# A change to a kernel

A Trainium2 kernel in raw Bass. Each change is traced through the code before it is run; then its result is given, and at the end why.

## The inputs

From the reference program:

~~~python
D_MODEL = 1024
BATCH = 1
SEQ = 256
DEPTH = 2
MEM_TOKENS = 256
HEAD_DIM = 64
MIX_WIDTH = D_MODEL
MEM_HEADS = 4
MEM_WIDTH = MEM_HEADS * HEAD_DIM
MAIN_WIDTH = MIX_WIDTH - MEM_WIDTH
S5_GROUP_DIM = 16
S5_GROUPS = MAIN_WIDTH // S5_GROUP_DIM
S5_STATE = 64
S5_DT_MIN = 0.001
S5_DT_MAX = 0.1
MOBA_HEADS = MAIN_WIDTH // HEAD_DIM
MOBA_KV_HEADS = 4
MOBA_GROUP = MOBA_HEADS // MOBA_KV_HEADS
KV_WIDTH = MOBA_KV_HEADS * HEAD_DIM
MOBA_BLOCK = 256
MOBA_TOP_BLOCKS = 3
MOBA_Q_CHUNK = 16
D_FF_DENSE = 256 * ((8 * D_MODEL // 3 + 255) // 256)
N_EXPERTS = 8
TOP_K = 2
D_FF_EXPERT = 7 * D_MODEL // 2
N_A_LAYERS = DEPTH // 2
RMS_EPS = 1e-6
NEG_INF = -1e30
kernel_name = "yoco_s5_moba_mem_moe_trunk"
~~~

The reference program's inputs, by name, type and shape:

~~~text
x: float32 [1, 256, 1024]
mem: float32 [1, 256, 1024]
l0_mix_norm: float32 [1024]
l0_w_in: float32 [1024, 1024]
l0_s5_lam_re: float32 [48, 64]
l0_s5_lam_im: float32 [48, 64]
l0_s5_log_dt: float32 [48]
l0_s5_b_re: float32 [48, 64, 16]
l0_s5_b_im: float32 [48, 64, 16]
l0_s5_c_re: float32 [48, 16, 64]
l0_s5_c_im: float32 [48, 16, 64]
l0_s5_d: float32 [768]
l0_s5_w_glu: float32 [768, 768]
l0_s5_b_glu: float32 [768]
l0_mem_norm: float32 [1024]
l0_w_mem_k: float32 [1024, 256]
l0_w_mem_v: float32 [1024, 256]
l0_mem_q_gain: float32 [64]
l0_mem_k_gain: float32 [64]
l0_w_out: float32 [1024, 1024]
l0_ffn_norm: float32 [1024]
l0_ffn_w_gate: float32 [1024, 2816]
l0_ffn_w_up: float32 [1024, 2816]
l0_ffn_w_down: float32 [2816, 1024]
kv_norm: float32 [1024]
kv_w_k: float32 [1024, 256]
kv_w_v: float32 [1024, 256]
kv_k_gain: float32 [64]
l1_mix_norm: float32 [1024]
l1_w_in: float32 [1024, 1024]
l1_moba_q_gain: float32 [64]
l1_mem_norm: float32 [1024]
l1_w_mem_k: float32 [1024, 256]
l1_w_mem_v: float32 [1024, 256]
l1_mem_q_gain: float32 [64]
l1_mem_k_gain: float32 [64]
l1_w_out: float32 [1024, 1024]
l1_ffn_norm: float32 [1024]
l1_moe_router: float32 [1024, 8]
l1_moe_w_gate: float32 [8, 1024, 3584]
l1_moe_w_up: float32 [8, 1024, 3584]
l1_moe_w_down: float32 [8, 3584, 1024]
~~~

## The kernel

This version passes the check below. Parts that the changes do not touch are left out, as marked.

~~~python
import math
import numpy as np
import concourse.bass as bass
from concourse import mybir
from contextlib import ExitStack
P = 128
T = 256
TM = T // P
D = 1024
KT = D // P
HD = 64
GROUPS, GDIM, NSTATE = 48, 16, 64
# ... lines 13 to 16 left out
NE, FFE = 8, 3584
CAP = 128
PASSES = -(-T // CAP)
NC_E = FFE // 512
EPS = 1e-6
SCALE = HD ** -0.5
NEG = -1e30
SLOT = 4096
# ... lines 25 to 31 stand in the diff
    fp, f32r, i32 = mybir.dt.float32, mybir.dt.float32r, mybir.dt.int32
    ALU, ACT, AX = mybir.AluOpType, mybir.ActivationFunctionType, mybir.AxisListType
    ctx = ExitStack()
    with ctx:
        ctx.enter_context(nc.allow_non_contiguous_dma(reason="short head gain vectors"))
        sems = {}
        def S(name):
            if name not in sems:
                sems[name] = ctx.enter_context(nc.semaphore(name))
            return sems[name]
        BASE, RING_END, END = -(-nc.sbuf_base // 64) * 64, NSLOT * SLOT, 53200
        ring = nc.alloc_sbuf_tensor_at("ring", [P, RING_END], fp, offset=BASE)
        work = nc.alloc_sbuf_tensor_at("work", [P, END - RING_END], fp, offset=BASE + 4 * RING_END)
        PS = [ctx.enter_context(nc.psum_tensor(f"bank{b}", [P, 512], fp)) for b in range(8)]
        def at(off, *shape, rows=P, row0=0):
            n = int(np.prod(shape))
            assert off >= RING_END or off + n <= RING_END
            v = ring[row0:row0 + rows, off:off + n] if off < RING_END else work[row0:row0 + rows, off - RING_END:off - RING_END + n]
            if len(shape) == 2:
                v = v.rearrange("p (a b) -> p a b", a=shape[0])
            if len(shape) == 3:
                v = v.rearrange("p (a b c) -> p a b c", a=shape[0], b=shape[1])
            return v
        def cut(off, end):
            cur = [off]
            def take(*shape, rows=P):
                n = int(np.prod(shape))
                v = at(cur[0], *shape, rows=rows)
                cur[0] += n
                assert cur[0] <= end, (cur[0], end)
                return v
            return take
        XS = at(28672, TM, D)
        HS0 = 30720
        HS = at(HS0, TM, D)
        HT0 = 32768
        HT = at(HT0, KT, T)
        CT0 = 34816
        CT = at(CT0, KT, T)
        A0, B0, C0 = 36864, 43008, 49152
        take_c = cut(C0, 53200)
# ... lines 73 to 75 left out
        iota = take_c(CAP)
# ... lines 77 to 89 left out
        ROUT = take_c(KT, NE)
        flag = take_c(1).bitcast(i32)
# ... lines 92 to 97 left out
        Ug = at(HT0, GROUPS, CHUNKS)
        VX = at(CT0, 2, PAIRS, CHUNKS)
        stp = at(HT0 + 1536, 2, 2, PAIRS)
        sq0 = at(CT0 + 1536, 512)
        CA = at(A0, 2, PAIRS, P)
        Wt = at(B0, 2, PAIRS, P)
        Kst = at(B0, PAIRS, P, rows=32)
        U4 = at(A0, STEPS, MAIN, rows=CHUNKS)
        U5 = at(A0, GROUPS, P, rows=CHUNKS, row0=CHUNKS)
        Ysb = at(B0, STEPS, PAIRS * GDIM, rows=64)
        Xbd = at(B0 + 3072, 2, PAIRS, 64)
        GT6 = at(32768, 6, T)
        misc = cut(8192, 12288)
# ... lines 111 to 116 left out
        tr = cut(18432, 24576)
# ... lines 118 to 124 left out
        assert 3000 + 1024 <= SLOT
        MEMR = at(CT0, TM, D)
        MT = [at(12288, KT, T), at(14336, KT, T)]
# ... lines 128 to 131 left out
        def hi_lo(name, off, *shape):
            return nc.alloc_sbuf_tensor_at(name, [P, *shape], f32r, offset=BASE + 4 * off)
        HTHL = hi_lo("ht_hl", HT0, 2, KT, T)
        FPART = hi_lo("fpart_hl", A0, NFP, 2, PART)
        HIDHL = hi_lo("hid_hl", B0, 2, 2, 4, T)
        SG0 = at(B0 + 4096, 4, T)
        HID0 = at(B0 + 5120, 4, T)
        PT1, KVR, VKV, kTkv = at(A0, 4, 2 * T), at(A0 + 2048, TM, 256), at(A0 + 2560, TM, 256), at(A0 + 3072, 4, T, rows=HD)
        TRI, ONES = at(A0 + 4096, P), at(A0 + 4224, P)
# ... lines 141 to 155 stand in the diff
        def mkrow(l, m):
            return MKR[:, 2 * l + m]
        M0_HEADS = [(h, kT[0][:, h], vM[0][:, :, h * HD:(h + 1) * HD], 6 + h // 2, h % 2) for h in range(4)]
        A1_HEADS = [(h, kTkv[:, h // 3], VKV[:, :, (h // 3) * HD:(h // 3 + 1) * HD], h // 2, h % 2) for h in range(12)] \
            + [(h, kT[1][:, h - 12], vM[1][:, :, (h - 12) * HD:(h - 11) * HD], h // 2, h % 2) for h in range(12, 16)]
        def cols(name, n0, n, kt=KT):
            return [(lambda s: s[:, 0:kt * n].rearrange("p (k n) -> p k n", k=kt),
                     w[name][:, n0:n0 + n].rearrange("(k p) n -> p k n", p=P))]
        def kv_pair(a, b):
            return [(lambda s: s[:, 0:2048].rearrange("p (k n) -> p k n", k=KT), w[a].rearrange("(k p) n -> p k n", p=P)),
                    (lambda s: s[:, 2048:4096].rearrange("p (k n) -> p k n", k=KT), w[b].rearrange("(k p) n -> p k n", p=P))]
        def rows_of(name, r0, r):
            return [(lambda s: s[:, 0:r // P * D].rearrange("p (k n) -> p k n", n=D),
                     w[name][r0:r0 + r, :].rearrange("(k p) n -> p k n", p=P))]
        FCH = [512] * 5 + [256]
# ... lines 171 to 185 left out
        def slot_of(n):
            return n % 2 if n < 6 else (n - 4) % NSLOT
        filled, need = [0] * NSLOT, []
# ... lines 189 to 191 left out
        items = [("g", 0), ("u", 0)]
        for c in range(1, NC_E):
            items += [("g", c), ("u", c), ("d", c - 1)]
        items += [("d", NC_E - 1)]
        NI = len(items)
        assert NI == 3 * NSLOT
        full = [S(f"slot_full{s}") for s in range(NSLOT)]
        def e_slot(q):
            return slot_of(NA + q)
        def e_need(q):
            s = e_slot(q)
            return filled[s] + 16 * (sum(e_slot(r) == s for r in range(q + 1)))
        bank_full = [S(f"bank_full{b}") for b in range(8)]
# ... lines 205 to 213 stand in the diff
                self.i, self.start = i, start
            def value(self, base, per):
                return self.i * per + (base - self.start * per)
            def count(self, name, k):
                pre, per = TALLY[name]
                return self.i * per + (pre + k)
            def weights(self, base):
                return self.i * (3 * 16) + base
        def unit(pe, key, b, turn=None):
# ... lines 223 to 229 left out
            return PS[b]
        def ready(ins, key):
            ins.then_inc(bank_full[units[key][0]], 1)
        def got(eng, key, turn=None):
            b, n = units[key]
            eng.wait_ge(bank_full[b], n + 1 if turn is None else turn.value(n + 1, PER[b]))
            return PS[b]
        def free(ins, key):
            ins.then_inc(bank_free[units[key][0]], 1)
# ... lines 239 to 250 stand in the diff
                got(eng, (key, "y", 1) if kind == "d" else (key, "gu", c, "gu".index(kind)), turn)
            else:
                eng.wait_ge(S("part_used"), turn.count("part_used", sum(r not in ends_bank for r in range(n + 1))))
        fparts, f_last = [], {}
        for name in NAMES:
            if name[0] in "gud" and name[1:].isdigit():
                c = int(name[1:])
                for j in range(KT * FCH[c] // PART):
# ... lines 259 to 270 left out
        def _(pe):
            mm = nc.tensor.matmul
            st = [0]
            def item(name):
                n = st[0]
                assert NAMES[n] == name, (NAMES[n], name)
                st[0] += 1
                pe.wait_ge(full[slot_of(n)], need[n])
                return at(slot_of(n) * SLOT, SLOT)
# ... lines 280 to 284 left out
            ready(transpose(p[:, 0:G_ROWS], grow, G_ROWS), "gT")
            for m in range(TM):
                pe.wait_ge(S(f"ld_x{m}"), 16)
            for q in range(4):
# ... lines 289 to 292 left out
                ready(last, ("xT0", q))
            def proj_half(name, src, tag, h, banks):
                s = item(name)
                for m in range(TM):
                    p = unit(pe, (tag, h, m), banks[2 * h + m])
                    for k in range(KT):
                        last = mm(p[:, :], lhsT=src[:, k, m * P:(m + 1) * P], rhs=s[:, k * 512:(k + 1) * 512],
                                  start=(k == 0), stop=(k == KT - 1))
                    ready(last, (tag, h, m))
# ... lines 302 to 310 left out
            for q in range(4):
# ... lines 312 to 315 left out
                ready(last, ("memT", q))
            for b, src, key in ((6, cm, "cm"), (7, pw, "pw")):
# ... lines 318 to 323 left out
                ready(last, "q_" + key)
            proj_half("win0b", HT, "win0", 1, (0, 1, 2, 3))
            pe.wait_ge(S("ld_c"), 64)
            for ri in range(2):
# ... lines 328 to 330 left out
                ready(last, ("cT", ri))
# ... lines 332 to 511 left out
            def three(p, xs, ws, start, stop, **kw):
                for q, (a, b) in enumerate(((0, 0), (1, 0), (0, 1))):
                    last = mm(p, lhsT=xs[a], rhs=ws[b], start=start and q == 0, stop=stop and q == 2, **kw)
                return last
            st[0] += len(f_last)
            for n, (kind, c, j) in enumerate(fparts):
# ... lines 518 to 520 left out
                if kind == "d" and j == 0:
                    pe.wait_ge(S("hid_lo"), c + 1)
                    if c == 0:
                        acc = [unit(pe, ("ffn", b), 4 + b) for b in range(4)]
                pe.wait_ge(S("f_lo"), n + 1)
                hl = FPART[:, n % NFP, 0], FPART[:, n % NFP, 1]
                if kind == "d":
                    for m in range(TM):
                        for b in range(2):
                            end = c == len(FCH) - 1 and j == nf - 1
# ... lines 531 to 534 left out
                else:
                    h, kpp = "gu".index(kind), PART // FCH[c]
                    for kk_ in range(kpp):
                        k = j * kpp + kk_
                        for f in range(nf):
                            o = kk_ * FCH[c] + f * P
                            last = three(hp[f][:, h * T:(h + 1) * T], [w_[:, o:o + P] for w_ in hl],
                                         [HTHL[:, x, k] for x in range(2)], h == 0 and k == 0, k == KT - 1,
                                         skip_group_check=True)
                            if h == 1 and k == KT - 1:
                                ready(last, ("h", c, f))
# ... lines 546 to 553 left out
            for m in range(TM):
# ... lines 555 to 557 left out
                ready(last, ("kvT", m))
# ... lines 559 to 561 left out
            for n in range(8):
# ... lines 563 to 567 left out
                ready(last, ("q1T", n))
# ... lines 569 to 590 left out
            for m in range(TM):
                for k in range(KT):
                    last = mm(p[:, m * NE:(m + 1) * NE], lhsT=HT[:, k, m * P:(m + 1) * P], rhs=ROUT[:, k],
                              start=(k == 0), stop=(k == KT - 1), skip_group_check=True)
            ready(last, "router")
# ... lines 596 to 598 left out
            for col, terms in ((0, ((TRI, 0),)), (1, ((ONES, 0), (TRI, 1))), (2, ((ONES, 0), (ONES, 1)))):
                for q, (mat, m) in enumerate(terms):
                    last = mm(p[:, col * NE:(col + 1) * NE], lhsT=mat, rhs=SEL[:, m],
                              start=(q == 0), stop=(q == len(terms) - 1), skip_group_check=True)
            ready(last, "place")
            y_base = [0, 0]
            def gather(turn, key):
                for b in range(2):
                    p = unit(pe, (key, "xg", b), 7 - b, turn)
                    for kk_ in range(4):
                        k = 4 * b + kk_
                        for m in range(TM):
                            last = mm(p[:, kk_ * CAP:(kk_ + 1) * CAP], lhsT=HS[:, m, k * P:(k + 1) * P],
                                      rhs=PICK[:, m], start=(kk_ == 0 and m == 0), stop=(m == TM - 1),
                                      skip_group_check=True)
                    ready(last, (key, "xg", b))
            def scatter(turn, key, bt, n, m):
                if n == 0 and m == 0:
                    for b in range(2):
                        pe.wait_ge(bank_free[4 + b], uses[4 + b] if bt is None else bt.value(y_base[b], 1))
                p = unit(pe, (key, "sc", n, m), 7, bt)
                ready(mm(p[:, :], lhsT=GATE[0:CAP, m * P:(m + 1) * P], rhs=YR[0:CAP, n * 512:(n + 1) * 512],
# ... lines 621 to 632 stand in the diff
                    for f in range(4):
                        last = transpose(p[:, f * CAP:(f + 1) * CAP], HID[0:CAP, f * P:(f + 1) * P], CAP)
                    ready(last, (key, "aT", c))
# ... lines 636 to 663 stand in the diff
                    if n in SC_AT:
                        scatter(turn, key, turn, *SC_AT[n])
                    if n in FLIP_AT:
                        flip(FLIP_AT[n])
                    if n == GT_AT:
                        pe.wait_ge(S("pgate"), turn.count("pgate", 1))
                        p2 = unit(pe, (key, "gt"), 7, turn)
                        for m in range(TM):
                            last = transpose(p2[0:CAP, m * P:(m + 1) * P], PG[:, m])
                        ready(last, (key, "gt"))
                    if n == XG_AT:
                        pe.wait_ge(S("pick"), turn.count("pick", 1))
                        gather(turn, key)
            pe.wait_ge(S("pick"), 1)
            pe.wait_ge(S("rows_f1"), TM)
            gather(None, "first")
            def passes(key, first, end):
                base = list(uses)
                y_base[:] = uses[4:6]
                with pe.Fori(first, end) as i:
                    expert(Turn(i, first), key)
                for b in range(8):
                    assert uses[b] - base[b] == PER[b], (b, uses[b] - base[b])
                    uses[b] = base[b] + PER[b] * (end - first)
                for n, m in SC_AT.values():
                    scatter(Turn(end, first), (key, "end"), None, n, m)
            passes("main", 0, NE)
            pe.wait_ge(S("flag"), 1)
            over = pe.value_load(flag[0:1, 0:1], min_val=0, max_val=1)
            with pe.If(over > 0):
                pe.wait_ge(S("gate_zero"), 1)
                passes("over", NE, PASSES * NE)
        @block.sync
        def _(sp):
            def used(n):
                if NAMES[n] in f_last:
                    f_free(sp, f_last[NAMES[n]])
                else:
# ... lines 702 to 708 stand in the diff
            for m in range(TM):
                sp.dma_start(XS[:, m], w["x"][0, m * P:(m + 1) * P, :]).then_inc(S(f"ld_x{m}"), 16)
            sp.wait_ge(S("ld_gains"), 16 * 8)
            def load(dst, src, sem):
                sp.dma_start(dst, src).then_inc(S(sem), 16)
            for n in range(NA):
# ... lines 715 to 718 left out
                else:
                    if n >= 6:
                        got(sp, ("yT", 2))
# ... lines 722 to 726 left out
                if n == 1:
                    for m in range(TM):
                        sp.dma_start(MEMR[:, m], w["mem"][0, m * P:(m + 1) * P, :]).then_inc(S(f"ld_mem{m}"), 16)
# ... lines 730 to 740 left out
                if NAMES[n] == "memkv1":
                    for h in range(2):
                        for m in range(TM):
                            read_out(sp, ("win0", h, m))
                    for s in range(STEPS):
                        for m in range(TM):
                            sp.dma_start(U4[m * 16:(m + 1) * 16, s], HS[s:P:STEPS, m, 0:MAIN]).then_inc(S(f"u_step{s}"), 16)
                if NAMES[n] == "glub":
                    sp.wait_ge(S("kst_d"), 1)
                    sp.wait_ge(S("tm_zero"), 1)
                    Tv = Tm.rearrange("p (g j) c -> p g j c", g=2)
                    for s in range(STEPS):
                        for g2 in range(2):
                            sp.dma_start(Tv[s * GDIM:(s + 1) * GDIM, g2, :, s * GDIM:P],
                                          Kst[g2 * GDIM:(g2 + 1) * GDIM, :, 0:P - s * GDIM]).then_inc(S("tm"), 16)
            def load_expert(e, q):
                kind, c = items[q]
                slot = at(e_slot(q) * SLOT, SLOT)
                if kind == "d":
                    src = w["l1_moe_w_down"][bass.ds(e, 1), c * 512:(c + 1) * 512, :].rearrange("e (k p) n -> p (e k) n", p=P)
                    sp.dma_start(slot.rearrange("p (k n) -> p k n", n=D), src).then_inc(full[e_slot(q)], 16)
                else:
                    src = w["l1_moe_w_gate" if kind == "g" else "l1_moe_w_up"][bass.ds(e, 1), :, c * 512:(c + 1) * 512] \
                        .rearrange("e (k p) n -> p (e k) n", p=P)
                    sp.dma_start(slot.rearrange("p (k n) -> p k n", n=512), src).then_inc(full[e_slot(q)], 16)
            EARLY = 2
            for q in range(NSLOT):
                used(max(n for n in range(NA) if slot_of(n) == e_slot(q)))
                load_expert(0, q)
            def rest(turn, i, key):
                for q in range(NSLOT, NI):
                    e_used(turn, q - NSLOT, key)
                    load_expert(i % NE, q)
            def first_items(turn, i, lo, hi, key):
                for q in range(lo, hi):
                    e_used(turn, NI - NSLOT + q, key)
                    load_expert((i + 1) % NE, q)
            def passes(key, first, end):
                with sp.Fori(first, end - 1) as i:
                    rest(Turn(i, first), i, key)
                    first_items(Turn(i, first), i, 0, NSLOT, key)
                rest(Turn(end - 1, first), end - 1, key)
                first_items(Turn(end - 1, first), end - 1, 0, EARLY, key)
            passes("main", 0, NE)
            sp.wait_ge(S("flag"), 1)
            over = sp.value_load(flag[0:1, 0:1], min_val=0, max_val=1)
            with sp.If(over > 0):
                first_items(Turn(NE - 1, 0), NE - 1, EARLY, NSLOT, "main")
                passes("over", NE, PASSES * NE)
            sp.wait_ge(S("x_final"), 1)
            sp.dma_start(out[0].rearrange("(m p) n -> p m n", p=P), XS).then_inc(S("stored"), 16)
            sp.wait_ge(S("stored"), 16)
        @block.gpsimd
        def _(pool):
# ... lines 795 to 800 left out
            g.iota(iota, pattern=[[1, CAP]], base=0, channel_multiplier=0, allow_small_or_imprecise_dtypes=True).then_inc(S("iota"), 1)
# ... lines 802 to 810 left out
            root("x0", 2, ss[:, 2:4], rs[:, 2:4], D)
            root("mem", 2, ss[:, 0:2], rs[:, 0:2], D)
# ... lines 813 to 825 left out
            complex_sums(Wt, "w", 0, (ALU.subtract, ALU.add))
# ... lines 827 to 835 left out
            complex_sums(CA, "ca", 12, (ALU.add, ALU.subtract))
# ... lines 837 to 845 left out
            root("f0", 2, ss[:, 0:2], rs[:, 0:2], D)
            root("kv", 2, ss[:, 2:4], rs[:, 2:4], D)
# ... lines 848 to 851 left out
            g.affine_select(out=TRI, in_=TRI, compare_op=ALU.is_gt, fill=0.0, base=0,
                            pattern=[[1, P]], channel_multiplier=-1).then_inc(S("tri"), 1)
            g.affine_select(out=MSK, in_=MSK, compare_op=ALU.is_ge, fill=NEG, base=0,
                            pattern=[[-1, P]], channel_multiplier=1).then_inc(S("tri"), 1)
# ... lines 856 to 878 stand in the diff
            def load(dst, src, sem):
                act.dma_start(dst, src).then_inc(S(sem), 16)
            load(lam_r.rearrange("j (g p) -> j g p", g=2), w["l0_s5_lam_re"].rearrange("(g j) p -> j g p", g=2), "ld_lam")
            load(lam_i.rearrange("j (g p) -> j g p", g=2), w["l0_s5_lam_im"].rearrange("(g j) p -> j g p", g=2), "ld_lam")
# ... lines 883 to 887 left out
            def square(src, tag, col, ld=None):
                for m in range(TM):
                    if ld:
                        act.wait_ge(S(f"{ld}{m}"), 16)
                    ac((at(12288, TM, D) if src is MEMR else HS)[:, m], src[:, m], ACT.Square,
                       accum_out=ss[:, col + m:col + m + 1]).then_inc(S("ss_" + tag), 1)
            def scale_rows(src, tag, col, done):
                act.wait_ge(S("rs_" + tag), 1)
                for m in range(TM):
                    ac(HS[:, m], src[:, m], ACT.Copy, scale=rs[:, col + m:col + m + 1]).then_inc(S(done), 1)
# ... lines 898 to 907 left out
            free(ac(gT, p[:, 0:G_ROWS], ACT.Copy), "gT")
            read_out(act, "gT")
            def gains_out(key, q, outs):
                p = got(act, (key, q))
                for dst, row in outs:
                    for a in range(2):
                        k = 2 * q + a
                        last = ac(dst[:, k], p[:, a * T:(a + 1) * T], ACT.Copy, scale=gT[:, row + k:row + k + 1])
                free(last, (key, q))
# ... lines 917 to 919 left out
            def kv_out(tag, col, rows, vals):
                for m in range(TM):
                    p = got(act, (tag, m))
                    ac(rows(m), p[:, 0:256], ACT.Copy, scale=rs[:, col + m:col + m + 1])
                    free(ac(vals(m), p[:, 256:512], ACT.Copy, scale=rs[:, col + m:col + m + 1]), (tag, m))
            act.wait_ge(S("rs_mem"), 1)
            act.wait_ge(S("rs_x0"), 1)
            def win0_out(h):
                for m in range(TM):
                    p = got(act, ("win0", h, m))
                    free(ac(HS[:, m, h * 512:(h + 1) * 512], p[:, :], ACT.Copy, scale=rs[:, 2 + m:3 + m]), ("win0", h, m))
# ... lines 931 to 934 left out
            for ri in range(2):
                p = got(act, ("cT", ri))
                free(ac(cT[:, ri], p[:, 0:PAIRS * GDIM], ACT.Copy, scale=1.0 if ri == 0 else -1.0), ("cT", ri))
            for s in range(0, STEPS, 2):
                act.wait_ge(S(f"u_step{s}"), 32)
                ac(U5[:, :, s * GDIM:(s + 1) * GDIM], U4[:, s].rearrange("p (g i) -> p g i", i=GDIM), ACT.Copy).then_inc(S("u5_act"), 1)
            kv_out("mkv0", 0, lambda m: mkrow(0, m), lambda m: vM[0][:, m])
            for n in range(3):
                p = got(act, ("Ug", n))
                free(ac(Ug[:, n * 16:(n + 1) * 16], p[:, :].rearrange("p (a c) -> p a c", a=16), ACT.Copy), ("Ug", n))
            kv_out("mkv1", 0, lambda m: mkrow(1, m), lambda m: vM[1][:, m])
            for n in range(12):
                p = got(act, ("Bm", n))
                ri, jq = n // 6, n % 6
                free(ac(Bm[:, ri, jq * 4:jq * 4 + 4], p[:, :].rearrange("p (a c) -> p a c", a=4), ACT.Copy), ("Bm", n))
            for n in range(3):
# ... lines 951 to 953 left out
                free(ac(dst, src, ACT.Copy), ("V", n))
            for jq in range(6):
                p = got(act, ("K", jq))
                free(ac(Kst[:, jq * 4:jq * 4 + 4], p[0:32, :].rearrange("p (a c) -> p a c", a=4), ACT.Copy), ("K", jq))
# ... lines 958 to 968 left out
            for g2 in range(2):
                ac(Xbd[g2 * 64:(g2 + 1) * 64, 1, :, g2 * 32 + 1:g2 * 32 + 32], VX[g2 * 64:(g2 + 1) * 64, 1, :, 0:31],
                   ACT.Copy).then_inc(S("xbd"), 1)
# ... lines 972 to 995 left out
            for n in range(1, 6, 2):
                p = got(act, ("Y", n))
                free(ac(Ysb[:, :, n * 64:(n + 1) * 64].rearrange("p k (a o) -> p k a o", a=4),
                        p[0:64, :].rearrange("p (a k o) -> p k a o", a=4, k=STEPS), ACT.Copy), ("Y", n))
            for n in range(3):
# ... lines 1001 to 1004 left out
                free(last, ("yT", n))
            for n in range(6):
# ... lines 1007 to 1009 left out
                free(ac(SIG[:, n % 2], p[:, 0:T], ACT.Sigmoid, bias=gT[:, G_BGLU + n:G_BGLU + n + 1]), ("glu", n))
# ... lines 1011 to 1021 left out
            def f_hi(n):
                kind, c, j = fparts[n]
                it = NAMES.index(f"{kind}{c}")
                if j == 0:
                    act.wait_ge(full[slot_of(it)], need[it])
                if n >= NFP:
                    f_free(act, n - NFP)
                ac(FPART[:, n % NFP, 0], at(slot_of(it) * SLOT + j * PART, PART), ACT.Copy).then_inc(S("f_hi"), 1)
# ... lines 1030 to 1036 left out
            for q in range(4):
                p = got(act, ("Tf0", q))
                for a in range(2):
                    k = 2 * q + a
                    last = ac(HTHL[:, 0, k], p[:, a * T:(a + 1) * T], ACT.Copy, scale=gT[:, G_FFN0 + k:G_FFN0 + k + 1])
                last.then_inc(S("ht_hi"), 1)
            for n in range(NFP, len(fparts) + NFP):
                if n < len(fparts):
                    f_hi(n)
                kind, c, j = fparts[n - NFP + 1] if n - NFP + 1 < len(fparts) else ("", 0, 0)
                if n - NFP + 1 in f_bank and kind == "u":
# ... lines 1048 to 1050 left out
                if n - NFP in f_bank and fparts[n - NFP][0] == "u":
# ... lines 1052 to 1055 left out
                    ac(HIDHL[:, c % 2, 0, 0:nf], HID0[:, 0:nf], ACT.Copy).then_inc(S("hid_hi"), 1)
# ... lines 1057 to 1060 left out
            for h in range(2):
                for m in range(TM):
                    p = got(act, ("win1", h, m))
                    free(ac(HS[:, m, h * 512:(h + 1) * 512], p[:, :], ACT.Copy, scale=rs[:, 2 + m:3 + m]), ("win1", h, m))
            for m in range(TM):
                p = got(act, ("kvT", m))
                free(ac(kTkv[:, :, m * P:(m + 1) * P], p[0:HD, :].rearrange("p (h t) -> p h t", h=4), ACT.Copy,
                        scale=gp[:, 2:3]), ("kvT", m))
            for n in range(1, 8, 2):
                p = got(act, ("q1T", n))
                free(ac(QT1[:, (n // 2) * 4:(n // 2) * 4 + 4, (n % 2) * P:(n % 2 + 1) * P],
                        p[0:HD, :].rearrange("p (h t) -> p h t", h=4), ACT.Copy), ("q1T", n))
# ... lines 1073 to 1075 left out
            for n in range(ng):
                pt_out("a1", n, PT1, lambda h: h < 12)
                if n + 2 < ng:
                    softmax("a1", n + 2, PB1, lambda h: h < 12, A1_HEADS)
# ... lines 1080 to 1092 stand in the diff
                    for a in range(4):
                        k = 4 * b + a
                        last = ac(XG[:, 0, k], p[:, a * CAP:(a + 1) * CAP], ACT.Copy, scale=gT[:, G_FFN1 + k:G_FFN1 + k + 1])
                    last.then_inc(S("hi_small"), 1)
# ... lines 1097 to 1113 stand in the diff
                    if k == XG_AT:
                        xg_out(turn, key)
                    if k == NPT - 1:
# ... lines 1117 to 1125 stand in the diff
            passes("main", 0, NE)
            act.wait_ge(S("flag"), 1)
            over = act.value_load(flag[0:1, 0:1], min_val=0, max_val=1)
            with act.If(over > 0):
                passes("over", NE, PASSES * NE)
        @block.vector
        def _(dve):
# ... lines 1133 to 1179 left out
            link(tt(t1, t1, t2, ALU.subtract))
            link(tt(fi, t1, zi, ALU.mult))
            def cmul(dr, di, ar, ai_, br, bi, n):
# ... lines 1183 to 1186 left out
                link(tt(dr, w0, w1, ALU.subtract))
# ... lines 1188 to 1319 left out
            def residual(keys):
                for h, m, key in keys:
                    p = got(dve, key)
                    x = XS[:, m, h * 512:(h + 1) * 512]
                    free(tt(x, x, p[:, :], ALU.add), key)
            def cols_out(tag, outs):
                for q in (0, 2):
# ... lines 1327 to 1331 left out
                    free(last, ("T" + tag, q))
            def f_lo(n):
                kind, c, j = fparts[n]
                it = NAMES.index(f"{kind}{c}")
                dve.wait_ge(S("f_hi"), n + 1)
                tt(FPART[:, n % NFP, 1], at(slot_of(it) * SLOT + j * PART, PART), FPART[:, n % NFP, 0].bitcast(fp),
                   ALU.subtract).then_inc(S("f_lo"), 1)
# ... lines 1339 to 1341 left out
            for q in range(4):
                dve.wait_ge(S("ht_hi"), q + 1)
                p = PS[units[("Tf0", q)][0]]
                for a in range(2):
                    k = 2 * q + a
                    last = v.scalar_tensor_tensor(HTHL[:, 1, k], p[:, a * T:(a + 1) * T], gT[:, G_FFN0 + k:G_FFN0 + k + 1],
                                                  HTHL[:, 0, k].bitcast(fp), ALU.mult, ALU.subtract)
                free(last, ("Tf0", q))
            n_sg = 0
            for n in range(NFP, len(fparts) + NFP):
                if n < len(fparts):
                    f_lo(n)
                if n - NFP + 1 in f_bank and n - NFP + 1 < len(fparts) and fparts[n - NFP + 1][0] == "u":
# ... lines 1355 to 1357 left out
                    for f in range(FCH[c] // P):
                        n_sg += 1
                        dve.wait_ge(S("sg0"), n_sg)
                        free(tt(HID0[:, f], SG0[:, f], PS[units[("h", c, f)][0]][:, T:2 * T], ALU.mult), ("h", c, f))
                if n - NFP in f_bank and fparts[n - NFP][0] == "u":
# ... lines 1363 to 1365 left out
                    tt(HIDHL[:, c % 2, 1, 0:nf], HID0[:, 0:nf], HIDHL[:, c % 2, 0, 0:nf].bitcast(fp),
                       ALU.subtract).then_inc(S("hid_lo"), 1)
# ... lines 1368 to 1376 left out
            for n in range(0, 8, 2):
                p = got(dve, ("q1T", n))
                free(v.tensor_copy(QT1[:, (n // 2) * 4:(n // 2) * 4 + 4, (n % 2) * P:(n % 2 + 1) * P],
# ... lines 1380 to 1396 left out
            v.memset(GATE, 0.0)
            link(v.memset(LOWER, 0.0))
            for e in range(1, NE):
                last = v.memset(LOWER[:, e, 0:e], 1.0)
# ... lines 1401 to 1406 stand in the diff
                last = tsc(LG[:, m], p[:, m * NE:(m + 1) * NE], rs[:, m:m + 1], None, ALU.mult)
            free(last, "router")
            read_out(dve, "router")
            for m in range(TM):
                me = LG[:, m].unsqueeze(2).to_broadcast([P, NE, NE])
                ot = LG[:, m].unsqueeze(1).to_broadcast([P, NE, NE])
# ... lines 1413 to 1418 left out
            link(v.tensor_reduce(out=vt[:, 0:2], in_=LG, axis=AX.X, op=ALU.max))
            tt(LG, LG, vt[:, 0:2].unsqueeze(2).to_broadcast([P, TM, NE]), ALU.subtract).then_inc(S("rt_d"), 1)
            dve.wait_ge(S("rt_e"), 1)
            link(tt(EX, EX, SEL, ALU.mult))
            link(v.tensor_reduce(out=vt[:, 2:4], in_=EX, axis=AX.X, op=ALU.add))
            link(v.reciprocal(vt[:, 4:6], vt[:, 2:4]))
            for r in range(PASSES):
                last = tt(GW[:, :, r * NE:(r + 1) * NE], EX, vt[:, 4:6].unsqueeze(2).to_broadcast([P, TM, NE]), ALU.mult)
            link(last)
            p = got(dve, "place")
            link(tsc(POS0, p[:, 0:TM * NE].rearrange("p (m e) -> p m e", m=TM), 1.0, None, ALU.add))
            link(tt(POS0, POS0, SEL, ALU.mult))
            link(v.memset(POS, -1.0))
            for r in range(PASSES):
                last = tsc(POS[:, :, r * NE:(r + 1) * NE], POS0, -1.0 - CAP * r, None, ALU.add)
            link(last)
            free(v.tensor_reduce(out=vt[:, 6:7], in_=p[:, 2 * NE:3 * NE], axis=AX.X, op=ALU.max), "place")
            read_out(dve, "place")
            tsc(flag, vt[:, 6:7], CAP + 0.5, None, ALU.is_gt).then_inc(S("flag"), 1)
            def pick(i):
# ... lines 1439 to 1449 stand in the diff
                    p = PS[7 - b]
                    for a in range(4):
                        k = 4 * b + a
                        last = v.scalar_tensor_tensor(XG[:, 1, k], p[:, a * CAP:(a + 1) * CAP], gT[:, G_FFN1 + k:G_FFN1 + k + 1],
                                                      XG[:, 0, k].bitcast(fp), ALU.mult, ALU.subtract)
                    free(last, (key, "xg", b))
            def x_add(turn, key, bt, n, m):
                p = got(dve, (key, "sc", n, m), bt)
                x = XS[:, m, n * 512:(n + 1) * 512]
                free(tt(x, x, p[:, :], ALU.add), (key, "sc", n, m))
# ... lines 1460 to 1471 stand in the diff
                    if k in SC_AT:
# ... lines 1473 to 1486 stand in the diff
                    if k == NPT - 1:
                        p = got(dve, (key, "y", 0), turn)
# ... lines 1489 to 1499 stand in the diff
                for n, m in SC_AT.values():
                    x_add(Turn(end, first), (key, "end"), None, n, m)
            passes("main", 0, NE)
            dve.wait_ge(S("flag"), 1)
            over = dve.value_load(flag[0:1, 0:1], min_val=0, max_val=1)
            with dve.If(over > 0):
                v.memset(GATE, 0.0).then_inc(S("gate_zero"), 1)
                passes("over", NE, PASSES * NE)
            v.memset(vt[:, 8:9], 0.0).then_inc(S("x_final"), 1)
# ... lines 1509 to 1514 left out
def kernel(**inputs):
# ... lines 1516 to 1521 left out
    for name in _INS:
        a = _np.ascontiguousarray(inputs[name])
        arrays["in_" + name] = a
        w[name] = nc.dram_tensor("in_" + name, a.shape, _mybir.dt.from_np(a.dtype), kind="ExternalInput").ap()
    out = nc.dram_tensor("out_x", (1, T, D), _mybir.dt.float32, kind="ExternalOutput").ap()
# ... lines 1527 to 1529 left out
~~~

## The check

Each version is built for the chip and then run in the instruction-level simulator with its race detector on. The run must end, and the outputs must be finite and agree with the reference within bounds. A version can fail by a data race, a semaphore race, a deadlock, NaN or inf, wrong values, a read of memory that it has not written, or a refusal by the build. The simulator fills memory that was never written with NaN and refuses most reads of bytes that still belong to an earlier tile.

## Change 1, to the kernel above

~~~diff
--- before.py
+++ after.py
@@ -25,7 +25,8 @@
 NSLOT = 7
 PART = SLOT // 4
 NFP = 3
-NPART = 6
+HALF = SLOT // 2
+NH = 6
 G_MIX0, G_MEM0, G_FFN0, G_KV, G_MIX1, G_MEM1, G_FFN1, G_BGLU = (8 * n for n in range(8))
 G_ROWS = 8 * 7 + 6
 def trunk(nc, w, out):
@@ -141,15 +142,21 @@
         MSK = at(A0 + 5120, P)
         QT1, PB1 = at(B0, 16, T, rows=HD), at(B0 + 4096, 4, 2 * T)
         sq1 = at(B0 + 4096, 2 * D)
-        PART_HL = hi_lo("part_hl", HT0, NPART, 2, PART)
+        HI = hi_lo("w_hi", HT0, NH, HALF)
+        LO = [hi_lo(f"w_lo{n}", n * SLOT, SLOT) for n in range(NSLOT)]
         XG = hi_lo("xg_hl", C0, 2, KT, CAP)
-        AT = hi_lo("at_hl", C0 + 2 * KT * CAP, 2, 4, CAP)
-        mo = cut(HT0 + NPART * 2 * PART, B0 + 6144)
+        AT0 = hi_lo("at0_hl", C0 + 2 * KT * CAP, 2, 4, CAP)
+        mo0 = HT0 + NH * HALF
+        mo = cut(mo0, B0 + 6144)
         PICK, PG, HID, YR, GATE, SG1 = mo(TM, CAP), mo(TM, CAP), mo(512), mo(D), mo(T), mo(512)
+        POS, GW = mo(TM, PASSES * NE + 1), mo(TM, PASSES * NE)
+        vt = mo(14)
+        AT1 = hi_lo("at1_hl", mo0 + 2896, 2, 4, CAP)
         LG, SEL, RNK, EX, POS0 = (mo(TM, NE) for _ in range(5))
         CMP, CMP2, LOWER = mo(NE, NE), mo(NE, NE), mo(NE, NE)
-        POS, GW = mo(TM, PASSES * NE + 1), mo(TM, PASSES * NE)
-        vt = mo(16)
+        AT = (AT0, AT1)
+        def w_hi(n):
+            return HI[:, (n + 1) % NH]
         def q_scale(tag, h):
             return hrs[:, 16:24].rearrange("p (m h) -> p m h", m=TM)[:, :, h] if tag == "m0" else \
                 hrs[:, 8:40].rearrange("p (m h) -> p m h", m=TM)[:, :, h]
@@ -205,9 +212,10 @@
         bank_free = [S(f"bank_free{b}") for b in range(8)]
         uses, units = [0] * 8, {}
         PER = [4, 4, 3, 3, 1, 1, NC_E + 1, 6]
-        NPT = 4 * NI
-        ends_bank = {4 * q + 3: items[q] for q in range(NI) if items[q][0] != "d" or items[q][1] == NC_E - 1}
-        TALLY = {"pick": (1, 1), "pgate": (0, 1), "hi": (0, NPT), "lo_dve": (0, 3 * NI), "lo_pool": (0, NI),
+        NPT = 2 * NI
+        assert NPT % NH == 0
+        ends_bank = {2 * q + 1: items[q] for q in range(NI) if items[q][0] != "d" or items[q][1] == NC_E - 1}
+        TALLY = {"pick": (1, 1), "pgate": (0, 1), "hi": (0, NPT), "lo": (0, NPT),
                  "part_used": (0, NPT - len(ends_bank)), "hi_small": (2, NC_E + 2)}
         class Turn:
             def __init__(self, i, start):
@@ -239,12 +247,12 @@
         def read_out(eng, key, turn=None):
             b, n = units[key]
             eng.wait_ge(bank_free[b], n + 1 if turn is None else turn.value(n + 1, PER[b]))
-        FLIP_AT = {4 * items.index(("g", c + 1)): c for c in range(NC_E - 1)}
-        FLIP_AT[4 * items.index(("d", NC_E - 2)) + 3] = NC_E - 1
-        SC_AT = {8 + 2 * r: (r // TM, r % TM) for r in range(2 * TM)}
-        GT_AT = 4 * items.index(("g", 3)) + 1
-        XG_AT = 4 * items.index(("d", NC_E - 2)) + 3
-        LEAD = 3
+        FLIP_AT = {2 * items.index(("g", c + 1)): c for c in range(NC_E - 1)}
+        FLIP_AT[2 * items.index(("d", NC_E - 2))] = NC_E - 1
+        SC_AT = {4 + r: (r // TM, r % TM) for r in range(2 * TM)}
+        GT_AT = 2 * items.index(("g", 3))
+        XG_AT = 2 * items.index(("d", NC_E - 2)) + 1
+        LEAD = NH - 1
         def part_free(eng, n, turn, key):
             if n in ends_bank:
                 kind, c = ends_bank[n]
@@ -621,12 +629,8 @@
                          start=True, stop=True), (key, "sc", n, m))
             def expert(turn, key):
                 def part(n):
-                    q, j = n // 4, n % 4
-                    if j < 3:
-                        pe.wait_ge(S("lo_dve"), turn.count("lo_dve", 3 * q + j + 1))
-                    else:
-                        pe.wait_ge(S("lo_pool"), turn.count("lo_pool", q + 1))
-                    return PART_HL[:, n % NPART, 0], PART_HL[:, n % NPART, 1]
+                    pe.wait_ge(S("lo"), turn.count("lo", n + 1))
+                    return w_hi(n), LO[e_slot(n // 2)][:, n % 2 * HALF:(n % 2 + 1) * HALF]
                 def flip(c):
                     read_out(pe, (key, "gu", c, 1), turn)
                     p = unit(pe, (key, "aT", c), 6, turn)
@@ -636,28 +640,30 @@
                 for b in range(2):
                     pe.wait_ge(bank_free[6 + b], turn.value(uses[6 + b], PER[6 + b]))
                 for n in range(NPT):
-                    (kind, c), j = items[n // 4], n % 4
+                    (kind, c), j = items[n // 2], n % 2
                     if kind == "d":
                         if j == 0:
                             read_out(pe, (key, "aT", c), turn)
                             if c == 0:
                                 acc = [unit(pe, (key, "y", b), 4 + b, turn) for b in range(2)]
                         hl = part(n)
-                        for b in range(2):
-                            last = three(acc[b][0:CAP, :], (AT[:, 0, j], AT[:, 1, j]),
-                                         [w_[:, b * 512:(b + 1) * 512] for w_ in hl],
-                                         c == 0 and j == 0, c == NC_E - 1 and j == 3)
-                            if c == NC_E - 1 and j == 3:
-                                ready(last, (key, "y", b))
+                        for f in (2 * j, 2 * j + 1):
+                            for b in range(2):
+                                o = f % 2 * D + b * 512
+                                last = three(acc[b][0:CAP, :], (AT[c % 2][:, 0, f], AT[c % 2][:, 1, f]),
+                                             [w_[:, o:o + 512] for w_ in hl],
+                                             c == 0 and f == 0, c == NC_E - 1 and f == 3)
+                                if c == NC_E - 1 and f == 3:
+                                    ready(last, (key, "y", b))
                     else:
                         if j == 0:
                             p = unit(pe, (key, "gu", c, "gu".index(kind)), 2 * (c % 2) + "gu".index(kind), turn)
                         hl = part(n)
-                        for a in range(2):
-                            k = 2 * j + a
+                        for a in range(4):
+                            k = 4 * j + a
                             last = three(p[0:CAP, :], (XG[:, 0, k], XG[:, 1, k]),
                                          [w_[:, a * 512:(a + 1) * 512] for w_ in hl], k == 0, k == KT - 1)
-                        if j == 3:
+                        if j == 1:
                             ready(last, (key, "gu", c, "gu".index(kind)))
                     if n not in ends_bank:
                         last.then_inc(S("part_used"), 1)
@@ -702,7 +708,7 @@
                     b, use = item_done[NAMES[n]]
                     sp.wait_ge(bank_full[b], use + 1)
             def e_used(turn, q, key):
-                part_free(sp, 4 * q + 3, turn, key)
+                part_free(sp, 2 * q + 1, turn, key)
             def load_static(n):
                 for dst, src in stream[n][1]:
                     sp.dma_start(dst(at(slot_of(n) * SLOT, SLOT)), src).then_inc(full[slot_of(n)], 16)
@@ -856,23 +862,6 @@
             root("kvh", 1, hss[:, 0:8], hrs[:, 0:8], HD)
             root("q1", 1, hss[:, 8:40], hrs[:, 8:40], HD)
             root("f1", 2, ss[:, 0:2], rs[:, 0:2], D)
-            def lo(turn, q):
-                n = 4 * q + 3
-                pool.wait_ge(S("hi"), turn.count("hi", n + 1))
-                b = n % NPART
-                g.tensor_tensor(PART_HL[:, b, 1], at(e_slot(q) * SLOT + 3 * PART, PART), PART_HL[:, b, 0].bitcast(fp),
-                                ALU.subtract).then_inc(S("lo_pool"), 1)
-            lo(Turn(0, 0), 0)
-            def passes(first, end):
-                with pool.Fori(first, end) as i:
-                    for q in range(1, NI):
-                        lo(Turn(i, first), q)
-                    lo(Turn(i + 1, first), 0)
-            passes(0, NE)
-            pool.wait_ge(S("flag"), 1)
-            over = pool.value_load(flag[0:1, 0:1], min_val=0, max_val=1)
-            with pool.If(over > 0):
-                passes(NE, PASSES * NE)
         @block.scalar
         def _(act):
             ac = nc.scalar.activation
@@ -1080,13 +1069,15 @@
             norm("f1", 0, [("wout1", h, m) for h in range(2) for m in range(TM)], rows=False)
             cols_out("f1", [(HT, G_FFN1)])
             scale_rows(XS, "f1", 0, "rows_f1")
+            def hi(n, q_turn):
+                q, j = n // 2, n % 2
+                if j == 0:
+                    act.wait_ge(full[e_slot(q)], q_turn.weights(e_need(q)))
+                ac(w_hi(n), at(e_slot(q) * SLOT + j * HALF, HALF), ACT.Copy).then_inc(S("hi"), 1)
+            for n in range(3):
+                hi(n, Turn(0, 0))
             act.wait_ge(S("rt_d"), 1)
             ac(EX, LG, ACT.Exp).then_inc(S("rt_e"), 1)
-            def hi(turn, n, q_turn):
-                q, j = n // 4, n % 4
-                if j == 0:
-                    act.wait_ge(full[e_slot(q)], q_turn.weights(e_need(q)))
-                ac(PART_HL[:, n % NPART, 0], at(e_slot(q) * SLOT + j * PART, PART), ACT.Copy).then_inc(S("hi"), 1)
             def xg_out(turn, key):
                 for b in range(2):
                     p = got(act, (key, "xg", b), turn)
@@ -1097,17 +1088,17 @@
             def expert(turn, key):
                 later = Turn(turn.i + 1, turn.start)
                 for s in range(NPT):
-                    n = s + NPART
+                    n = s + NH
                     part_free(act, s, turn, key)
-                    hi(turn, n % NPT, turn if n < NPT else later)
+                    hi(n % NPT, turn if n < NPT else later)
                     k = n - LEAD
-                    if k < NPT and k % 4 == 3 and items[k // 4][0] == "g":
-                        c = items[k // 4][1]
+                    if k < NPT and k % 2 == 1 and items[k // 2][0] == "g":
+                        c = items[k // 2][1]
                         p = got(act, (key, "gu", c, 0), turn)
                         free(ac(SG1[0:CAP], p[0:CAP, :], ACT.Silu), (key, "gu", c, 0))
                     if k in FLIP_AT:
                         p = got(act, (key, "aT", FLIP_AT[k]), turn)
-                        ac(AT[:, 0].rearrange("p f t -> p (f t)"), p[:, 0:4 * CAP], ACT.Copy).then_inc(S("hi_small"), 1)
+                        ac(AT[FLIP_AT[k] % 2][:, 0].rearrange("p f t -> p (f t)"), p[:, 0:4 * CAP], ACT.Copy).then_inc(S("hi_small"), 1)
                     if k == GT_AT:
                         p = got(act, (key, "gt"), turn)
                         free(ac(GATE[0:CAP], p[0:CAP, 0:T], ACT.Copy), (key, "gt"))
@@ -1117,9 +1108,10 @@
                         p = got(act, (key, "y", 1), turn)
                         free(ac(YR[0:CAP, 512:1024], p[0:CAP, :], ACT.Copy), (key, "y", 1))
             got(act, "place")
-            for n in range(NPART):
-                hi(None, n, Turn(0, 0))
+            hi(3, Turn(0, 0))
             xg_out(None, "first")
+            for n in range(4, NH):
+                hi(n, Turn(0, 0))
             def passes(key, first, end):
                 with act.Fori(first, end) as i:
                     expert(Turn(i, first), key)
@@ -1401,6 +1393,13 @@
             link(last)
             residual([(h, m, ("wout1", h, m)) for h in range(2) for m in range(TM)])
             cols_out("f1", [(HT, G_FFN1)])
+            def lo(turn, n):
+                q, j = n // 2, n % 2
+                dve.wait_ge(S("hi"), turn.count("hi", n + 1))
+                tt(LO[e_slot(q)][:, j * HALF:(j + 1) * HALF], at(e_slot(q) * SLOT + j * HALF, HALF), w_hi(n).bitcast(fp),
+                   ALU.subtract).then_inc(S("lo"), 1)
+            for n in range(2):
+                lo(Turn(0, 0), n)
             p = got(dve, "router")
             dve.wait_ge(S("rs_f1"), 1)
             for m in range(TM):
@@ -1439,11 +1438,6 @@
                 for m in range(TM):
                     last = tsc(PICK[:, m], iota, POS[:, m, bass.ds(i, 1)], None, ALU.is_equal)
                 last.then_inc(S("pick"), 1)
-            def lo(turn, n):
-                q, j, b = n // 4, n % 4, n % NPART
-                dve.wait_ge(S("hi"), turn.count("hi", n + 1))
-                tt(PART_HL[:, b, 1], at(e_slot(q) * SLOT + j * PART, PART), PART_HL[:, b, 0].bitcast(fp),
-                   ALU.subtract).then_inc(S("lo_dve"), 1)
             def xg_out(turn, key):
                 for b in range(2):
                     dve.wait_ge(S("hi_small"), b + 1 if turn is None else turn.count("hi_small", NC_E + b + 1))
@@ -1460,12 +1454,11 @@
             def expert(turn, key):
                 later = Turn(turn.i + 1, turn.start)
                 for s in range(NPT):
-                    n = s + NPART
-                    if n % 4 < 3:
-                        lo(turn if n < NPT else later, n % NPT)
+                    n = s + NH
+                    lo(turn if n < NPT else later, n % NPT)
                     k = n - LEAD
-                    if k < NPT and k % 4 == 3 and items[k // 4][0] == "u":
-                        c = items[k // 4][1]
+                    if k < NPT and k % 2 == 1 and items[k // 2][0] == "u":
+                        c = items[k // 2][1]
                         p = got(dve, (key, "gu", c, 1), turn)
                         read_out(dve, (key, "gu", c, 0), turn)
                         free(tt(HID[0:CAP], SG1[0:CAP], p[0:CAP, :], ALU.mult), (key, "gu", c, 1))
@@ -1473,14 +1466,15 @@
                         x_add(turn, key, turn, *SC_AT[k])
                     if k in FLIP_AT:
                         dve.wait_ge(S("hi_small"), turn.count("hi_small", FLIP_AT[k] + 1))
-                        free(tt(AT[:, 1].rearrange("p f t -> p (f t)"), PS[6][:, 0:4 * CAP],
-                                AT[:, 0].rearrange("p f t -> p (f t)").bitcast(fp), ALU.subtract), (key, "aT", FLIP_AT[k]))
-                    if k == GT_AT - 8:
+                        a_hl = AT[FLIP_AT[k] % 2]
+                        free(tt(a_hl[:, 1].rearrange("p f t -> p (f t)"), PS[6][:, 0:4 * CAP],
+                                a_hl[:, 0].rearrange("p f t -> p (f t)").bitcast(fp), ALU.subtract), (key, "aT", FLIP_AT[k]))
+                    if k == GT_AT - 4:
                         dve.wait_ge(S("pick"), turn.count("pick", 0))
                         for m in range(TM):
                             last = tsc(PG[:, m], PICK[:, m], GW[:, m, bass.ds(turn.i, 1)], None, ALU.mult)
                         last.then_inc(S("pgate"), 1)
-                    if k == GT_AT + 8:
+                    if k == GT_AT + 4:
                         pick(turn.i + 1)
                     if k == XG_AT:
                         xg_out(turn, key)
@@ -1489,11 +1483,10 @@
                         free(v.tensor_copy(YR[0:CAP, 0:512], p[0:CAP, :]), (key, "y", 0))
             dve.wait_ge(S("iota"), 1)
             pick(0)
-            for n in range(NPART):
-                if n % 4 < 3:
-                    lo(Turn(0, 0), n)
-                if n == 2:
-                    xg_out(None, "first")
+            lo(Turn(0, 0), 2)
+            xg_out(None, "first")
+            for n in range(3, NH):
+                lo(Turn(0, 0), n)
             def passes(key, first, end):
                 with dve.Fori(first, end) as i:
                     expert(Turn(i, first), key)
~~~

### Trace

**Step 1, the hunks in order.**
- Constants: `NPART` goes; `HALF` = 2048 and `NH` = 6 come.
- Buffers: `PART_HL` becomes `HI` (six halves at HT0) plus `LO[n]`, which aliases ring slot n. `AT` becomes `AT0`/`AT1`. `POS`, `GW`, `vt` move, and `vt` shrinks to 14.
- Counts: `NPT` = 2·NI, new `ends_bank`, and one tally `lo` in place of `lo_dve`/`lo_pool`.
- Schedule: `FLIP_AT`, `SC_AT`, `GT_AT`, `XG_AT` in half-slot units; `LEAD` = 5.
- PE: `part` waits on `lo`; loops cover two halves per item.
- SP: `e_used` waits on part 2q+1.
- Pool: its `lo` block goes.
- ACT: `hi` moves up, three calls before `rt_d`; the steady lookahead is `NH`.
- DVE: `lo` covers every part, in place in the ring; start-up order changes.

**Step 2, space and aliases.** `HI` covers 32768 to 45056, so `mo0` = 45056 as before. `PICK` to `SG1` take 2816, `POS` 34, `GW` 32, `vt` 14, together 2896. `AT1` therefore starts on `LG` and ends at 3920 of 4096, so it fits. Does `AT1` damage routing scratch? Scratch ends at 2896+80+192 = 3168, inside `AT1`. `AT1` is first written at flip 1 of expert 0. PE reaches that after `gather(None, "first")` and many `lo` parts, which DVE issues after its `place` work and `pick(0)`. The scratch is dead by then. The printed `vt` uses reach column 8, so 14 is enough.

**Step 3, early `hi`.** `w_hi(n)` uses `HI[:, (n + 1) % NH]`. Parts 0, 1, 2 go to buffers 1, 2, 3 (34816 to 40960), which cover CT and A0 to A0+4096. Is `HT`, read by the router matmul, overwritten? `HT` is buffer 0, which is part 5, issued after `got(act, "place")`. `TRI` and `ONES` lie at 40960 in buffer 4, which is part 3, also after `place`. CT and PT1/VKV/kTkv feed attention and wout1. ACT passes `cols_out("f1", ...)` first, whose transposes follow wout1's results, though the bodies of `norm` and `cols_out` are left out.

**Step 4, in-place `lo`.** `tt(LO[...], at(slot half), w_hi(n).bitcast(fp), ALU.subtract)` reads and writes the same addresses elementwise. Both inputs are in SBUF on all partitions. ACT's read of the raw half is ordered by `dve.wait_ge(S("hi"), ...)`. PE's read follows `lo`. The refill follows `part_free(sp, 2 * q + 1, ...)`, a PE completion. The ring is safe against overwrite. The Pool removal takes `lo_pool` and its only printed wait with it.

**Step 5, HI reuse.** ACT at s waits `part_free(act, s)` and then writes part s+6 into the same buffer. NPT = 42 and 42 % 6 = 0, so the wrap into the next expert keeps the mapping.

**Step 6, the schedule.** Items are g0 u0 g1 u1 d0 g2 u2 d1 … g6 u6 d5 d6, with indexes 0 to 20. `FLIP_AT` is 4, 10, 16, 22, 28, 34 and 38 (c = 6). k runs 1 to 42, and no key is 0. Flip 6 after part 38 falls between the halves of d5. d5 uses `AT[1]` and flip 6 writes `AT[0]`, so part 39 reads intact data. For other c, ACT's `got` of aT c follows d(c−1) in PE order. `SG1` and `HID` are guarded because g(c+1) finishes after flip c, which waited on DVE's free of gu c 1. On bank 6 the order is aT 6 at 38 and xg at 39, eight uses per expert, which agrees with `PER`. `hi_small` runs flip 0 to 6 and then xg, nine in all, as tallied.

**Step 7, scatter and gate.** Scatters sit at 4 to 7, gt at 16, PG at 12, pick at 20, xg at 39. `GATE` is rewritten only after gt, hence after the scatters. `YR` is rewritten at k = 41. The order holds.

**Step 8, lookahead against weight loads.** How far does ACT run past the last part of an expert? At s = 36 to 41, n = 42 to 47, so n % NPT = 0 to 5, for `later`. With q = n // 2 these are items 0, 1 and 2 of the next expert. In the old code six quarter parts reached n // 4 = 0 and 1 only. `hi` at j = 0 does `act.wait_ge(full[e_slot(q)], q_turn.weights(e_need(q)))`.

Middle trip, i = 3: SP runs `first_items(..., 0, NSLOT, key)`, so item 2 of expert 4 is loaded once its slot's item 16 is used (part 33). This is satisfied.

Last main trip, i = 7: SP leaves its loop (`sp.Fori(first, end - 1)`), runs `rest`, then `first_items(..., 0, EARLY, key)` with `EARLY = 2`, a line the diff does not touch. Only items 0 and 1 are loaded for the trip after.

**Step 9, following item 2.** Slot `e_slot(2)` is filled three times per expert: 24 fills for experts 0 to 7. At s = 40, n = 46, part 4, q = 2, j = 0, the ACT wait is 8·48 + e_need(2), which is the 25th fill. Can SP still supply it? After EARLY, SP waits `flag` and issues items 2 to 6 only under `sp.If(over > 0)`.
- With no overflow, that load never comes. ACT stops at s = 40. DVE at s = 40 waits in `lo` for `hi` of that part, before its k = 41 copy of `y` 0. `x_final` is never raised, and SP waits on it for ever.
- With overflow, the fill arrives and main finishes, but `passes("over", 8, 16)` ends with the same `EARLY` and ACT stops at s = 40 of i = 15.

Both branches block. ACT's own wait on `part_free(40)` is met (PE has lo(40) and lo(41)), so the stop is exactly the `full` wait.

**Step 10, remaining places.** Start-up needs items 0 to 2 of expert 0, and SP loads all seven first, so it runs. Operands `XG`, `AT`, `HI`, `LO` are all f32r for `three`, and slices of 512 fit one bank.

**Step 11, weighing.** No ordering fault was found in the aliases, and no build rule is broken in the printed lines. The certain fault is the lookahead of three items against two prefetched ones: ACT is expected to wait for ever on `full[e_slot(2)]` at the end of the last trip, with DVE and SP behind it. The forecast is a deadlock.

Verdict before the run: it deadlocks (chance of passing: 4 in 100).

### Result

The version deadlocked.

~~~text
DeadlockException: Deadlock detected!
simulate(): machine quiescent with 7 timeline(s) still parked — deadlock:
  The program has branches, so an instruction said to be still to come may never run.
  Core 0: ACT is stuck at I-6075 (Activation, kernel.py:1076): slot_full1 (Sem101) is 512 and must be >= 528. SP I-4819 (DMACopy, kernel.py:771) would have added 16, but SP has gone past it and it hasn't run.
  Core 0: PL is stuck at I-8152 (EventSemaphore, just after kernel.py:816): barrier_Pool_Activation_PE_DVE_SP_gather (Sem96) is 0 and must be >= 4. SP I-8149 (Drain, just after kernel.py:797) would add 1, but comes 2 instructions after I-5010, where SP is stuck; 3 more instructions would add to it.
  Core 0: DVE is stuck at I-7774 (TensorTensor, kernel.py:1399): hi (Sem210) is 340 and must be >= 341. ACT I-5817 (Activation, kernel.py:1076) adds 1 on each pass of its loop, and ACT is stuck in that loop at I-6075; 83 more instructions would add to it.
  Core 0: PE is stuck at I-3657 (EventSemaphore, just before kernel.py:628): bank_free4 (Sem119) is 38 and must be >= 39. DVE I-7778 (TensorCopy, kernel.py:1483) adds 1 on each pass of its loop, and DVE is stuck in that loop at I-7774; 1 more instruction would add to it.
  Core 0: SP is stuck at I-5010 (DMACopy, kernel.py:797): x_final (Sem171) is 0 and must be >= 1. DVE I-8134 (Memset, kernel.py:1501) would add 1, but comes 172 instructions after I-7774, where DVE is stuck.
~~~

## Trying a fix

Steps 8 and 9 found this: `slot_full1` at 512 is 32 fills, 528 is `8 * 48 + 144` for item 2, and DVE's missing `hi` 341 is part 4, after 336. `EARLY` must cover the `NH // 2` items that ACT reads ahead, in both `passes`.

~~~diff
--- before.py
+++ after.py
@@ -770,5 +770,5 @@
                         .rearrange("e (k p) n -> p (e k) n", p=P)
                     sp.dma_start(slot.rearrange("p (k n) -> p k n", n=512), src).then_inc(full[e_slot(q)], 16)
-            EARLY = 2
+            EARLY = NH // 2
             for q in range(NSLOT):
                 used(max(n for n in range(NA) if slot_of(n) == e_slot(q)))
~~~

SP now prefetches items 0, 1 and 2 after each last trip, and under `over` it resumes at item 3, so nothing is loaded twice. The new load waits for item 16, part 33, which PE finishes before ACT needs it at s = 40. All three loads are waited for by ACT. The remaining risk is an aliasing race or wrong values that the deadlock hid; the trace found none in the printed lines. Chance of passing: 88 in 100.

The patched version passed the check.

The pass confirms that the third unconditional load ends the stall when the overflow branch is skipped; it does not show that branch's last trip, and the patched version was not run on a chip. The patch cures the fault and adds no wait between compute engines. Its cost, when no further trip follows, is one more load that ACT and DVE read but no matmul uses. Peeling the last trip so that ACT and DVE skip parts 4 and 5 of the next one should serve too, provided that the overflow branch is given those two parts before its first trip; this was not run.

## Why change 1 failed

The deciding rule comes from the code: every item that ACT's lookahead touches past the last trip needs a load that SP issues on every path. Before the change, six quarter parts reached `n // 4` = 0 and 1 only, so two loads sufficed. A chip would hang too: the wait has no increment, and an unsatisfiable wait is what the Trainium skill's page "Debugging Trainium Hangs" names as a kernel-level cause.

The trace in hindsight. Steps 8 and 9 decided it, and both hold for the path without overflow, which is the one that ran. The overflow half of step 9, the stop at i = 15, was not run. Step 3 leaned on the left-out bodies of `norm` and `cols_out`; the patched version's pass shows that the simulator found no fault in those aliases, the in-place `lo` or the `AT1` placement, and settles nothing about the chip.

To carry over. When a change enlarges the unit by which one engine runs ahead across a loop's end, recount how many items that lookahead touches, and compare it with the number that the loading queue issues, on every path, for the trip after the last one.
